# A change to a kernel

A Trainium2 kernel in raw Bass. Each change is traced through the code before it is run; then its result is given, and at the end why.

## The inputs

From the reference program:

~~~python
D_MODEL = 2048
BATCH = 1
SEQ = 256
DEPTH = 1
MIX_WIDTH = D_MODEL
POOL_WIDTH = MIX_WIDTH // 2
POOL_WINDOWS = (2, 4, 8, 16)
POOL_GROUP = POOL_WIDTH // len(POOL_WINDOWS)
FOX_WIDTH = MIX_WIDTH - POOL_WIDTH
FOX_HEADS = 8
FOX_HEAD_DIM = FOX_WIDTH // FOX_HEADS
Q_BLOCK = 128
IN_COLS = POOL_WIDTH + 3 * FOX_WIDTH + FOX_HEADS
N_MEM = 256
XATTN_HEADS = 4
XATTN_HEAD_DIM = D_MODEL // XATTN_HEADS
PEER_HEADS = 8
PEER_KEYS = 128
PEER_EXPERTS = PEER_KEYS * PEER_KEYS
PEER_QUERY_DIM = 256
PEER_HALF = PEER_QUERY_DIM // 2
PEER_TOPK = 16
PEER_TOKEN_CHUNK = 128
EPS = 1e-6
kernel_name = "hymba_pool_fox_peer_layer"
_drawn_inputs = setup_inputs
def setup_inputs(seed: int = 0) -> dict:
    key = jax.random.key(seed)
    ks = jax.random.split(key, 24)
    n = jax.random.normal
    D = D_MODEL
    f32 = jnp.float32
    return {
        "x": n(ks[0], (BATCH, SEQ, D), f32),
        "mem": n(ks[1], (BATCH, N_MEM, D), f32),
        "mix_norm": 1.0 + 0.05 * n(ks[2], (DEPTH, D), f32),
        "w_in": n(ks[3], (DEPTH, D, IN_COLS), f32) * D ** -0.5,
        "b_forget": 3.0 + 0.1 * n(ks[4], (DEPTH, FOX_HEADS), f32),
        "pool_w": n(ks[5], (DEPTH, len(POOL_WINDOWS), POOL_GROUP, POOL_GROUP), f32) * POOL_GROUP ** -0.5,
        "pool_scale": 1.0 + 0.1 * n(ks[6], (DEPTH, POOL_WIDTH), f32),
        "w_out": n(ks[7], (DEPTH, MIX_WIDTH, D), f32) * MIX_WIDTH ** -0.5,
        "xattn_norm": 1.0 + 0.05 * n(ks[8], (DEPTH, D), f32),
        "mem_norm": 1.0 + 0.05 * n(ks[9], (DEPTH, D), f32),
        "xattn_wq": n(ks[10], (DEPTH, D, D), f32) * D ** -0.5,
        "xattn_wk": n(ks[11], (DEPTH, D, D), f32) * D ** -0.5,
        "xattn_wv": n(ks[12], (DEPTH, D, D), f32) * D ** -0.5,
        "xattn_wo": n(ks[13], (DEPTH, D, D), f32) * D ** -0.5,
        "peer_norm": 1.0 + 0.05 * n(ks[14], (DEPTH, D), f32),
        "peer_wq": n(ks[15], (DEPTH, D, PEER_HEADS * PEER_QUERY_DIM), f32) * D ** -0.5,
        "peer_sub_keys": n(ks[16], (DEPTH, PEER_HEADS, 2, PEER_KEYS, PEER_HALF), f32) * PEER_HALF ** -0.5,
        "peer_u": n(ks[17], (DEPTH, PEER_EXPERTS, D), f32) * D ** -0.5,
        "peer_v": n(ks[18], (DEPTH, PEER_EXPERTS, D), f32) * 0.3,
        "final_norm": 1.0 + 0.05 * n(ks[19], (D,), f32),
    }
def setup_inputs(seed=0):
    import zlib
    import numpy as np
    out = dict(_drawn_inputs(seed))
    spreads = {}
    factors = {'b_forget': 24.424, 'xattn_norm': 5.683, 'mem_norm': 4.429, 'peer_norm': 6.705}
    for name, (base, spread) in spreads.items():
        noise = np.random.default_rng([zlib.crc32(name.encode()), seed]).standard_normal(out[name].shape)
        drawn = base * np.exp(spread * noise) if base else spread * noise
        out[name] = __import__('jax').numpy.asarray(drawn.astype(out[name].dtype))
    for name, factor in factors.items():
        out[name] = (out[name] * factor).astype(out[name].dtype)
    return out
~~~

## The kernel

This version passes the check below. Parts that the changes do not touch are left out, as marked.

~~~python
import concourse.bass as bass
from concourse import mybir
from contextlib import ExitStack
class Steps:
    def __init__(self, engine, semaphore, passed=None):
        self.engine, self.semaphore, self.passed, self.n = engine, semaphore, passed, 0
    def __call__(self, instruction, apart=False):
        instruction.then_inc(self.semaphore, 1)
        self.n, self.steps = self.n + 1, self.steps + 1
        self.engine.wait_ge(self.semaphore, self.n)
        if apart:
            self.engine.sem_inc(self.passed, 1)
# ... lines 13 to 23 left out
):
    F32, F32R, BF16, U32 = mybir.dt.float32, mybir.dt.float32r, mybir.dt.bfloat16, mybir.dt.uint32
    ALU, ACT, AX = mybir.AluOpType, mybir.ActivationFunctionType, mybir.AxisListType
    P = 128
    S, D = x.shape[1], x.shape[2]
    TT = S // P
    KT = D // P
    PW = pool_scale.shape[1]
# ... lines 32 to 38 left out
    PH = peer_sub_keys.shape[1]
    KEYS = peer_sub_keys.shape[3]
    TOP = 16
    EPS = 1e-6
    LOW, MASKED = -3.0e38, -1.0e30
    assert TT == 2 and FD == P and XT == 4 and KEYS == P and S == mem.shape[1]
    CW, KC = 512, 2
    CH = KT // KC
    RING = 4
    HALF = CH // 2
    CT = CW // P
    assert HALF == RING
    ITEMS = {}
    at = 0
    for name, cols in (("in", PW + 3 * (D - PW)), ("k", D), ("v", D), ("out", D), ("q", D), ("o", D), ("peer", D)):
        ITEMS[name] = (at, cols // CW)
        at += cols // CW
    LAST = at - 1
# ... lines 57 to 61 left out
    KB = 1024
    at_h, at_t1, at_t2 = base, base + 16 * KB, base + 48 * KB
    at_k, at_v, at_f = base + 80 * KB, base + 96 * KB, base + 120 * KB
    at_raw, at_split, at_small = base + 140 * KB, base + 156 * KB, base + 188 * KB
    small = [at_small]
    def put(name, shape, dt, offset=None):
        size = 4 if dt != BF16 else 2
        for n in shape[1:]:
            size *= n
        if offset is None:
            offset, small[0] = small[0], small[0] + (size + 31) // 32 * 32
        return nc.alloc_sbuf_tensor_at(name, shape, dt, offset=offset)
    h = put("h", [P, TT, D], F32, at_h)
# ... lines 75 to 80 stand in the diff
    inv = put("inv", [P, len(WINDOWS), S], F32, at_t2 + 8 * KB)
    diff = put("diff", [P, len(WINDOWS) * GT, S], F32, at_t2 + 12 * KB)
    sel = put("sel", [FH, FH, P], F32, at_t2 + 20 * KB)
    sel_r = put("sel_r", [FH, FH, P], F32R, at_t2 + 24 * KB)
    cum = put("cum", [FH, S], F32, at_t2 + 28 * KB)
    cum_hi = put("cum_hi", [FH, S], F32R, at_t2 + 29 * KB)
# ... lines 87 to 96 left out
    scores = put("scores", [P, TT, PH * 2 * KEYS], F32, at_v)
# ... lines 98 to 109 left out
    pq = put("pq", [P, 2, CT, S], F32, at_f)
# ... lines 111 to 123 left out
    G_MIX, G_MEM, G_X, G_PEER, G_POOL = 0, KT, 2 * KT, 3 * KT, 4 * KT
# ... lines 125 to 129 left out
    rstd = put("rstd", [P, TT], F32)
# ... lines 131 to 157 left out
    idx_u = put("idx_u", [P, 2, TOP], U32)
    idx_v = put("idx_v", [P, 2, TOP], U32)
# ... lines 160 to 165 left out
    w_q_r, w_o_r, w_peer_r = rows(xattn_wq), rows(xattn_wo), rows(peer_wq)
    u_rows, v_rows = peer_u.rearrange("o n d -> (o n) d"), peer_v.rearrange("o n d -> (o n) d")
    with ExitStack() as ctx:
        acc = ctx.enter_context(nc.psum_tensor("acc", [P, 2, 2, CW], F32))
        misc = ctx.enter_context(nc.psum_tensor("misc", [P, 4, CW], F32))
        def sem(name):
            return ctx.enter_context(nc.semaphore(name))
        mem_landed, small_landed, pool_landed = sem("mem_landed"), sem("small_landed"), sem("pool_landed")
        sk_landed, pgain_landed, fgain_landed, out_landed = sem("sk_landed"), sem("pgain_landed"), sem("fgain_landed"), sem("out_landed")
# ... lines 175 to 181 stand in the diff
        normed_ready = [sem(f"normed_ready{t}") for t in range(TT)]
        tr_ready, tr_hi, tr_lo = sem("tr_ready"), sem("tr_hi"), sem("tr_lo")
        f_done, fa_ready, fl_ready, cum_ready = sem("f_done"), sem("fa_ready"), sem("fl_ready"), sem("cum_ready")
        diff_ready, poolT_done = sem("diff_ready"), sem("poolT_done")
        qk_done, qk_read, fneg_ready, fexp_done, fp_ready = sem("qk_done"), sem("qk_read"), sem("fneg_ready"), sem("fexp_done"), sem("fp_ready")
        pT_done, pT_copied, fo_done, fo_hi, fo_lo = sem("pT_done"), sem("pT_copied"), sem("fo_done"), sem("fo_hi"), sem("fo_lo")
        h_copied = sem("h_copied")
# ... lines 189 to 195 stand in the diff
        dot_done, gelu_done, wts_ready, diag_ready, v_used = sem("dot_done"), sem("gelu_done"), sem("wts_ready"), sem("diag_ready"), sem("v_used")
        y_gained, y_rstd = sem("y_gained"), sem("y_rstd")
        y_done, y_added, y_squared, y_var, y_root, y_ready = sem("y_done"), sem("y_added"), sem("y_squared"), sem("y_var"), sem("y_root"), sem("y_ready")
        dve_step, act_step, pool_step, passed = sem("dve_step"), sem("act_step"), sem("pool_step"), sem("passed")
        x_squared, table_ready, zero_ready, v_added, y_scaled = sem("x_squared"), sem("table_ready"), sem("zero_ready"), sem("v_added"), sem("y_scaled")
# ... lines 201 to 204 left out
        HW = CW // 2
        WKC = KC * CW // HW
        FIRST = ITEMS["peer"][0]
        def head_chunk(slot, kt, col, width):
            at = kt * HW + col
            return slot[:, at // CW, at % CW:at % CW + width]
        def xo_bank(u):
            return acc[:, 1, u % 2, :] if u % 4 < 2 else misc[:, u % 4, :]
        PAIRS = KT // 2
# ... lines 214 to 223 stand in the diff
        def _(sp):
            def item(n, w, i, first=False, chunks=range(CH)):
                for j in chunks:
                    if not (first and j < RING):
                        sp.wait_ge((lo_even, lo_odd)[j % 2], n * HALF + (j // 2 - 1))
                    sp.dma_start(raw[:, j % RING, :, :],
                                 w[:, j * KC:(j + 1) * KC, bass.ts(i, CW)]).then_inc(raw_landed[j % RING], 16)
            for t in range(TT):
                sp.dma_start(h[:, t, :], x[0, t * P:(t + 1) * P, :]).then_inc(x_landed[t], 16)
            n0, _ = ITEMS["in"]
# ... lines 234 to 245 left out
            for name, w in (("k", w_k_r), ("v", w_v_r), ("out", w_out_r), ("q", w_q_r)):
                n0, items = ITEMS[name]
                with sp.Fori(0, items) as i:
                    item(i + n0, w, i)
            n0, items = ITEMS["o"]
            item(n0, w_o_r, 0, chunks=range(HALF))
            sp.wait_ge(xpT_done, XH)
            sp.dma_start(skraw[:, :, :], peer_sub_keys[0].rearrange("h c k d -> k (h c) d")).then_inc(sk_landed, 16)
            item(n0, w_o_r, 0, chunks=range(HALF, CH))
            sp.wait_ge(xo_done, 2 * XH)
            sp.dma_start(peer_gain[:, :], peer_norm[0:1, :].to_broadcast([P, D])).then_inc(pgain_landed, 16)
# ... lines 257 to 269 stand in the diff
                for half in range(2):
                    sp.wait_ge((y_scaled, y_ready)[half], c + 1)
                    cols = slice(half * D // 2, (half + 1) * D // 2)
                    sp.dma_start(out[0, c * P:(c + 1) * P, cols], y_out[:, c, cols]).then_inc(out_landed, 16)
            sp.wait_ge(out_landed, 16 * 2 * TT)
        @block.gpsimd
        def _(pool):
# ... lines 277 to 280 left out
            def low_parts(n, half, chunks=None):
                for j in chunks or range(half * HALF, half * HALF + HALF, 2):
                    pool.wait_ge(hi_done, n * CH + (j + 1))
                    nc.gpsimd.tensor_tensor(w_lo[:, j % RING, :, :], raw[:, j % RING, :, :],
                                            w_hi[:, j % RING, :, :].bitcast(F32), ALU.subtract).then_inc(lo_even, 1)
# ... lines 286 to 297 left out
                           allow_small_or_imprecise_dtypes=True).then_inc(consts, 1)
            step(nc.gpsimd.iota(inv[:, 0, :], pattern=[[1, S]], base=1, channel_multiplier=0,
                                allow_small_or_imprecise_dtypes=True))
# ... lines 301 to 309 stand in the diff
                nc.gpsimd.indirect_dma_start(
                    out=u_ring[:, k % 4, :], out_offset=None, in_=u_rows,
                    in_offset=bass.IndirectOffsetOnAxis(ap=idx_u[:, q, k:k + 1], axis=0)).then_inc(u_landed[k % 4], 16)
            def gather_v(g, q, k, fresh=False):
                if not (fresh and k < 4):
                    wait_apart(pool, v_used, g * TOP + (k - 3))
                nc.gpsimd.indirect_dma_start(
                    out=v_ring[:, k % 4, :], out_offset=None, in_=v_rows,
                    in_offset=bass.IndirectOffsetOnAxis(ap=idx_v[:, q, k:k + 1], axis=0)).then_inc(v_landed[k % 4], 16)
            def period(p, q):
                pool.wait_ge(routed, p + 1)
                pool.wait_ge(idx_v_ready, p)
# ... lines 322 to 345 stand in the diff
            pool.wait_ge(idx_v_ready, GROUPS)
            for k in range(TOP):
                if k - 4 in BY_DVE:
                    pool.wait_ge(v_added, BY_DVE.index(k - 4) + 1)
                elif k >= 4:
# ... lines 351 to 357 left out
        def _(act):
            def high_parts(n, half, first=False, chunks=None):
                for j in chunks or range(half * HALF, half * HALF + HALF):
                    act.wait_ge(raw_landed[j % RING], n * (2 * 16) + 16 * (j // RING + 1))
                    if not first:
                        act.wait_ge(chunk_used, n * CH + (j - RING + 1))
                    nc.scalar.activation(w_hi[:, j % RING, :, :], raw[:, j % RING, :, :], ACT.Copy).then_inc(hi_done, 1)
# ... lines 365 to 372 left out
            def pair_hi(pair, bank, hi, kt, gain):
                act.wait_ge(tr_ready, pair + 1)
                for kk in range(2):
                    ins = nc.scalar.activation(hi[:, bass.ds(kt + kk, 1), :], misc[:, bank, kk * S:(kk + 1) * S], ACT.Copy,
                                               scale=gains[:, bass.ds(kt + (gain + kk), 1)])
# ... lines 378 to 427 left out
            for p in range(PAIRS):
                act.wait_ge(tr_ready, PAIR0["mem"] + p + 1)
                for kk in range(2):
                    ins = nc.scalar.activation(t2_hi[:, 2 * p + kk, :], misc[:, p % 4, kk * S:(kk + 1) * S], ACT.Copy,
                                               scale=gains[:, G_MEM + 2 * p + kk:G_MEM + 2 * p + kk + 1])
                ins.then_inc(tr_hi, 1)
            n0, _ = ITEMS["k"]
# ... lines 435 to 437 left out
            for f in range(FH):
                if f == FH // 2:
                    high_parts(n0 + 1, 1)
                for t in range(TT):
                    part = foxs[:, f, t * P:(2 * t + 1) * P]
# ... lines 443 to 455 left out
            n0, items = ITEMS["v"]
# ... lines 457 to 459 left out
            def turn_hi(pair0, i, hi, gain):
                for p in range(2):
                    pair_hi(pair0 + 2 * i + p, 2 * (i % 2) + p, hi, 4 * i + 2 * p, gain)
            def residual_items(name, hi, gain, pair0, squares0):
                n0, items = ITEMS[name]
                for i in range(items):
# ... lines 466 to 472 stand in the diff
            def x_exps(i):
                q = i % 2
                for t in range(TT):
                    act.wait_ge(xneg_ready, i * TT + t + 1)
                    nc.scalar.activation(xp[:, i, t, :], misc[:, 2 * q + t, 0:S], ACT.Exp, bias=xneg[:, q, t:t + 1],
                                         scale=xfac[:, t:t + 1], accum_out=xsum[:, q, t:t + 1]).then_inc(xexp_done, 1)
            residual_items("out", t2_hi, G_X, PAIR0["h1"], 4)
            n0, items = ITEMS["q"]
            for i in range(items):
# ... lines 482 to 484 left out
                else:
                    turn_hi(PAIR0["h1"], ITEMS["out"][1] - 1, t2_hi, G_X)
                    root(3)
                high_parts(n0 + i + 1, 0)
            x_exps(XH - 1)
            for u in range(2 * XH):
# ... lines 491 to 503 stand in the diff
                                     accum_out=exp_sum[:, 0:1]).then_inc(gexp_done, 1)
            def diagonals(g, q, ks=range(TOP), fresh=False):
                act.wait_ge(wts_ready, g + 1)
                for k in ks:
                    if not fresh:
                        act.wait_ge(v_used, g * TOP + (k - 3))
                    nc.scalar.activation(diag[:, k % 4, :], ident[:, :], ACT.Copy, scale=wts[:, q, k:k + 1]).then_inc(diag_ready, 1)
            def gelu(g, q, c):
                act.wait_ge(dot_done, g * TOP + TOP)
                nc.scalar.activation(acts[:, q, :], dots[:, q, :], ACT.Gelu, scale=rstd[:, c:c + 1]).then_inc(gelu_done, 1)
            def period(p, q, c, second=False, last=False):
                if second:
                    diagonals(p - 1, 1 - q, range(4), fresh=True)
                if not last:
                    gate_exp(p + 1)
                diagonals(p - 1, 1 - q, range(4 if second else 0, TOP))
                gelu(p, q, c)
            def finish(c):
                for i in range(4):
# ... lines 523 to 525 left out
                    nc.scalar.activation(junk[:, i % 2, :], y_sum[:, c, i * CW:(i + 1) * CW], ACT.Square,
                                         accum_out=sq[:, c, i:i + 1]).then_inc(y_squared, 1)
                act.wait_ge(y_var, c + 1)
                nc.scalar.activation(rt[:, c:c + 1], ss[:, c:c + 1], ACT.Sqrt).then_inc(y_root, 1)
# ... lines 530 to 539 stand in the diff
                act.wait_ge(rstd_ready, 4)
                for t in range(TT):
# ... lines 542 to 555 stand in the diff
            period(1, 1, 0, second=True)
            for c in range(TT):
                with act.Fori(c * PH // 2 + 1 - c, (c + 1) * PH // 2 - c) as b:
                    period(b * 2, 0, c)
                    period(b * 2 + 1, 1, c)
# ... lines 561 to 570 left out
        def _(dve):
            step = Steps(dve, dve_step, passed=passed)
            def low_parts(n, half, chunks=None):
                for j in chunks or range(half * HALF + 1, half * HALF + HALF, 2):
                    dve.wait_ge(hi_done, n * CH + (j + 1))
                    nc.vector.tensor_tensor(w_lo[:, j % RING, :, :], raw[:, j % RING, :, :],
                                            w_hi[:, j % RING, :, :].bitcast(F32), ALU.subtract).then_inc(lo_odd, 1)
# ... lines 578 to 728 left out
            def fox_low(f):
                kt = PW // P + f
# ... lines 731 to 745 left out
            n0, items = ITEMS["v"]
# ... lines 747 to 753 left out
            def turn_lo(pair0, i, hi, lo, gain):
                for p in range(2):
                    pair_lo(tr_hi, pair0 + 4 + 2 * i + p + 1, 2 * (i % 2) + p, hi, lo, 4 * i + 2 * p, gain)
            def residual_items(name, hi, lo, gain, pair0):
# ... lines 758 to 774 stand in the diff
                        step(nc.vector.tensor_tensor(hn[:, :, i * CW:(i + 1) * CW], hs[:, i % 2, :, :],
                                                     peer_gain[:, i * CW:(i + 1) * CW].unsqueeze(1).to_broadcast([P, TT, CW]), ALU.mult))
            def x_max(i):
                q = i % 2
                for t in range(TT):
                    dve.wait_ge(xs_done, i * TT + t + 1)
                    step(nc.vector.tensor_reduce(xmax[:, q, t:t + 1], misc[:, 2 * q + t, 0:S], AX.X, ALU.max))
                    nc.vector.tensor_scalar(xneg[:, q, t:t + 1], xmax[:, q, t:t + 1], xfac[:, t:t + 1], -1.0,
                                            ALU.mult, ALU.mult).then_inc(xneg_ready, 1)
# ... lines 784 to 791 left out
            n0, items = ITEMS["q"]
# ... lines 793 to 818 left out
                x_turned(hd)
            for u in range(2 * XH - 4, 2 * XH):
# ... lines 821 to 837 stand in the diff
                    for row in rows[:-1]:
                        op(*row)
                    step(op(*rows[-1]), apart=apart)
                each(lambda values, left, maxima, places: nc.vector.max(maxima[:, 0:8], values), True)
                for values, left, maxima, places in rows:
                    nc.vector.max_index(places[:, 0:8], maxima[:, 0:8], values)
# ... lines 844 to 855 stand in the diff
                nc.vector.tensor_scalar(neg_best[:, :], best[:, 0:1], -1.0, None, ALU.mult).then_inc(nbest_ready, 1)
                nc.vector.tensor_scalar(ab[:, 0, :], pos[:, :], 4, None, ALU.logical_shift_right)
                step(nc.vector.tensor_scalar(ab[:, 1, :], pos[:, :], TOP - 1, None, ALU.bitwise_and))
                step(nc.vector.tensor_tensor(hot[:, :, :, :].rearrange("p a k i -> p (a k) i"),
                                             ab[:, :, :].rearrange("p a k -> p (a k)").unsqueeze(2).to_broadcast([P, 2 * TOP, TOP]),
                                             iota[:, :].unsqueeze(1).to_broadcast([P, 2 * TOP, TOP]), ALU.is_equal))
                step(nc.vector.tensor_tensor(hot[:, :, :, :], hot[:, :, :, :],
                                             top_at[:, :, :].unsqueeze(2).to_broadcast([P, 2, TOP, TOP]), ALU.mult))
                step(nc.vector.tensor_reduce(picked[:, :, :], hot[:, :, :, :], AX.X, ALU.add))
                nc.vector.scalar_tensor_tensor(idx_u[:, q, :], picked[:, 0, :], float(KEYS), picked[:, 1, :],
                                               ALU.mult, ALU.add).then_inc(routed, 1)
            def gates(g, q):
                dve.wait_ge(gexp_done, g + 1)
                step(nc.vector.reciprocal(exp_rec[:, :], exp_sum[:, :]))
                step(nc.vector.tensor_scalar(gate[:, q, :], exps[:, :], exp_rec[:, 0:1], None, ALU.mult))
            ROUTE_STEPS = 1 + 4 + 1 + 4 + 4 + 2
            def weights(g, q, fresh=False):
                dve.wait_ge(gelu_done, g + 1)
                if not fresh:
                    dve.wait_ge(diag_ready, g * TOP - (TOP - 1))
                nc.vector.tensor_tensor(wts[:, q, :], acts[:, q, :], gate[:, q, :], ALU.mult).then_inc(wts_ready, 1)
            def dot_products(g, q, c, ks, first=False):
                for k in ks:
                    dve.wait_ge(u_landed[k % 4], g * (16 * TOP // 4) + 16 * (k // 4 + 1))
                    if not (first and k == 0):
# ... lines 881 to 900 stand in the diff
                    dve.wait_ge(y_done, 1)
                else:
                    dve.wait_ge(v_landed[k % 4], GROUPS * (16 * TOP // 4))
                for i in range(4):
                    cols = slice(i * CW, (i + 1) * CW)
# ... lines 906 to 916 left out
                nc.vector.tensor_scalar(ss[:, c:c + 1], ss[:, c:c + 1], 1.0 / D, EPS, ALU.mult, ALU.add).then_inc(y_var, 1)
                dve.wait_ge(y_root, c + 1)
                nc.vector.reciprocal(rstd[:, c:c + 1], rt[:, c:c + 1]).then_inc(y_rstd, 1)
                dve.wait_ge(y_rstd, c + 1)
                nc.vector.scalar_tensor_tensor(y_out[:, c, D // 2:D], y_sum[:, c, D // 2:D], rstd[:, c:c + 1], final_gain[:, D // 2:D],
                                               ALU.mult, ALU.mult).then_inc(y_ready, 1)
            def two_periods(b, c, next_c, last=False):
                head = b * 2 - c * PH
# ... lines 925 to 960 stand in the diff
                two_periods(i + 1, 0, 0)
            step.leave(HB - 2)
            two_periods(HB - 1, 0, 1)
            with dve.Fori(0, HB - 1) as i:
# ... lines 965 to 982 left out
        def _(pe):
            def chunk_ready(n, j):
                pe.wait_ge((lo_even, lo_odd)[j % 2], n * HALF + (j // 2 + 1))
            def products(n, q, hi, lo, turned, between={}, ready=None):
# ... lines 987 to 1073 left out
            n0, items = ITEMS["k"]
            products(n0, 0, t2_hi, t2_lo, True, ready=(tr_lo, PAIRS + 4),
                     between={j: lambda j=j: [normed_pair(p, PAIRS + 1) for p in (4 + 2 * j, 5 + 2 * j)] for j in range(2)})
# ... lines 1077 to 1098 left out
            n0, items = ITEMS["v"]
            with pe.Fori(0, items // 2) as b:
                for q in range(2):
                    products(b * 2 + (n0 + q), q, t2_hi, t2_lo, False)
            pe.wait_ge(fo_lo, FH)
            def turn(name, pair0, i):
# ... lines 1105 to 1111 stand in the diff
                for p in range(4):
                    for a in range(4):
                        ins = nc.tensor.transpose(misc[:, p, a * P:(a + 1) * P], skraw[:, 4 * p + a, :], ident[:, :])
                    ins.then_inc(skT_done, 1)
            def residual_items(name, hi, lo, pair0, ready=None, first={}):
                n0, items = ITEMS[name]
                for i in range(items):
                    products(n0 + i, i % 2, hi, lo, False, ready=None if i else ready,
                             between={HALF - 1: lambda: turn(name, pair0, i - 1)} if i else first)
# ... lines 1121 to 1155 left out
            n0, items = ITEMS["q"]
            for i in range(items):
                products(n0 + i, i % 2, t2_hi, t2_lo, True, ready=None if i else (tr_lo, PAIR0["h1"] + 4),
                         between={HALF - 1: (lambda: x_scores(i - 1)) if i else (lambda: turn("out", PAIR0["h1"], ITEMS["out"][1] - 1))})
            x_turn(0)
            x_scores(XH - 1)
            x_turn(1)
            for hd in range(XH):
                x_values(hd)
# ... lines 1165 to 1211 stand in the diff
                banks = [misc[:, n, :] for n in range(4)] if c == 0 else [acc[:, n // 2, n % 2, :] for n in range(4)]
                for o in banks:
                    nc.tensor.matmul(o, zeros[:, 0:P], zeros[:, :], start=True, stop=False)
                with pe.Fori(c * PH, (c + 1) * PH - c) as g:
                    for k in range(TOP):
                        pe.wait_ge(v_landed[k % 4], g * (16 * TOP // 4) + 16 * (k // 4 + 1))
# ... lines 1218 to 1252 left out
~~~

## The check

Each version is built for the chip and then run in the instruction-level simulator with its race detector on. The run must end, and the outputs must be finite and agree with the reference within bounds. A version can fail by a data race, a semaphore race, a deadlock, NaN or inf, wrong values, a read of memory that it has not written, or a refusal by the build. The simulator fills memory that was never written with NaN and refuses most reads of bytes that still belong to an earlier tile.

## Change 1, to the kernel above

~~~diff
--- before.py
+++ after.py
@@ -75,6 +75,9 @@
     t1_hi, t1_lo = put("t1_hi", [P, KT, S], F32R, at_t1), put("t1_lo", [P, KT, S], F32R, at_t1 + 16 * KB)
     t2_hi, t2_lo = put("t2_hi", [P, KT, S], F32R, at_t2), put("t2_lo", [P, KT, S], F32R, at_t2 + 16 * KB)
     raw = put("raw", [P, RING, KC, CW], F32, at_raw)
+    SLOTS = 3 * RING
+    praw = put("praw", [P, SLOTS, KC, CW], F32, at_raw)
+    t2f = put("t2f", [P, KT, S], F32, at_t2)
     w_hi = put("w_hi", [P, RING, KC, CW], F32R, at_split)
     w_lo = put("w_lo", [P, RING, KC, CW], F32R, at_split + 16 * KB)
     poolw = put("poolw", [P, len(WINDOWS), GT, GT * P], F32, at_t2)
@@ -175,7 +178,8 @@
         x_landed = [sem(f"x_landed{t}") for t in range(TT)]
         raw_landed = [sem(f"raw_landed{s}") for s in range(RING)]
         hi_done, lo_even, lo_odd, chunk_used = sem("hi_done"), sem("lo_even"), sem("lo_odd"), sem("chunk_used")
-        acc_free, half_read = sem("acc_free"), sem("half_read")
+        acc_free, head_done, head_read = sem("acc_free"), sem("head_done"), sem("head_read")
+        peer_landed, peer_used = [sem(f"peer_landed{s}") for s in range(SLOTS)], sem("peer_used")
         consts, gains_T, gains_ready, wf_hi_done, wf_ready = sem("consts"), sem("gains_T"), sem("gains_ready"), sem("wf_hi_done"), sem("wf_ready")
         inv_ready = sem("inv_ready")
         squares, var_ready, root_ready, rstd_ready = sem("squares"), sem("var_ready"), sem("root_ready"), sem("rstd_ready")
@@ -189,7 +193,7 @@
         xs_done, xneg_ready, xexp_done, xp_ready = sem("xs_done"), sem("xneg_ready"), sem("xexp_done"), sem("xp_ready")
         xpT_done, xpT_copied, xo_done, xo_hi, xo_lo = sem("xpT_done"), sem("xpT_copied"), sem("xo_done"), sem("xo_hi"), sem("xo_lo")
         skT_done, skT_copied, ps_done = sem("skT_done"), sem("skT_copied"), sem("ps_done")
-        first_scores, scores_ready = sem("first_scores"), sem("scores_ready")
+        first_scores, second_scores, scores_ready = sem("first_scores"), sem("second_scores"), sem("scores_ready")
         u_landed = [sem(f"u_landed{s}") for s in range(4)]
         v_landed = [sem(f"v_landed{s}") for s in range(4)]
         routed, idx_v_ready, nbest_ready, gexp_done = sem("routed"), sem("idx_v_ready"), sem("nbest_ready"), sem("gexp_done")
@@ -214,10 +218,8 @@
         PAIR0 = {"x": 0, "mem": PAIRS, "h1": 2 * PAIRS, "h2": 3 * PAIRS}
         BY_DVE = [2, 5, 8, 11, 12, 13, 14, 15]
         BY_PE = [k for k in range(TOP) if k not in BY_DVE]
-        E0 = ITEMS["peer"][0]
-        EARLY = [(None, range(0, 4)), ((E0 + 1, 0, (2,)), ()), ((E0 + 1, 1, (HALF,)), range(4, 7)), ((E0 + 1, 1, (HALF + 2,)), ()),
-                 ((E0 + 2, 0, (0,)), range(7, 10)), ((E0 + 2, 0, (2,)), ()), ((E0 + 2, 1, (HALF,)), range(10, 11)),
-                 ((E0 + 2, 1, (HALF + 2,)), range(11, 13)), ((E0 + 3, 0), range(13, 16)), ((E0 + 3, 1), ())]
+        PC = CH * ITEMS["peer"][1]
+        AHEAD = 12
         def score_batch(b):
             return (b * HW, HW) if b < 2 else ((b - 1) * CW, CW)
         @block.sync
@@ -257,13 +259,20 @@
             with sp.Fori(1, items) as i:
                 item(i + n0, w_o_r, i)
             n0, items = ITEMS["peer"]
-            for j in range(CH):
-                sp.wait_ge((lo_even, lo_odd)[j % 2], n0 * HALF + (j // 2 - 1))
-                kt = j % HALF * WKC
-                sp.dma_start(raw[:, j % RING, :, :].rearrange("p k (a c) -> p (k a) c", c=HW),
-                             w_peer_r[:, kt:kt + WKC, j // HALF * HW:(j // HALF + 1) * HW]).then_inc(raw_landed[j % RING], 16)
-            with sp.Fori(1, items) as i:
-                item(i + n0, w_peer_r, i)
+            for c in range(PC):
+                i, j, u = c // CH, c % CH, c % SLOTS
+                if c < RING:
+                    sp.wait_ge((lo_even, lo_odd)[u % 2], n0 * HALF + (u // 2 - 1))
+                elif c < SLOTS:
+                    sp.wait_ge(chunk_used, n0 * CH - HALF + (u % RING + 1))
+                else:
+                    sp.wait_ge(peer_used, c - SLOTS + 1)
+                if i == 0:
+                    kt = j % HALF * WKC
+                    sp.dma_start(praw[:, u, :, :].rearrange("p k (a c) -> p (k a) c", c=HW),
+                                 w_peer_r[:, kt:kt + WKC, j // HALF * HW:(j // HALF + 1) * HW]).then_inc(peer_landed[u], 16)
+                else:
+                    sp.dma_start(praw[:, u, :, :], w_peer_r[:, j * KC:(j + 1) * KC, i * CW:(i + 1) * CW]).then_inc(peer_landed[u], 16)
             sp.wait_ge(scores_ready, items)
             sp.dma_start(final_gain[:, :], final_norm.rearrange("(o d) -> o d", o=1).to_broadcast([P, D])).then_inc(fgain_landed, 16)
             for c in range(TT):
@@ -301,9 +310,10 @@
             for g in range(len(WINDOWS) - 1, -1, -1):
                 step(nc.gpsimd.tensor_scalar(inv[:, g, :], inv[:, 0, :], float(WINDOWS[g]), None, ALU.min))
             pool.sem_inc(inv_ready, 1)
-            with pool.Fori(1, ITEMS["peer"][0]) as n:
+            with pool.Fori(1, ITEMS["peer"][0] - 1) as n:
                 low_parts(n, 1)
                 low_parts(n + 1, 0)
+            low_parts(ITEMS["peer"][0] - 1, 1)
             def gather_u(p, q, k, fresh=False):
                 if not (fresh and k < 4):
                     wait_apart(pool, dot_done, p * TOP + (k - 3))
@@ -322,24 +332,19 @@
                 for k in range(TOP):
                     gather_u(p, q, k)
                     gather_v(p - 1, 1 - q, k)
-            n0, _ = ITEMS["peer"]
-            low_parts(n0, 1)
-            low_parts(n0 + 1, 0, chunks=(0,))
             pool.wait_ge(routed, 1)
-            for part, ks in EARLY:
-                if part is not None:
-                    low_parts(*part)
-                for k in ks:
-                    gather_u(0, 0, k, fresh=True)
+            pool.wait_ge(chunk_used, ITEMS["peer"][0] * CH)
+            for k in range(TOP):
+                gather_u(0, 0, k, fresh=True)
             pool.wait_ge(routed, 2)
-            for k in range(4):
+            for k in range(AHEAD):
                 gather_u(1, 1, k)
             pool.wait_ge(idx_v_ready, 1)
-            pool.wait_ge(chunk_used, LAST * CH + CH)
+            pool.wait_ge(peer_used, PC)
             for k in range(TOP):
                 gather_v(0, 0, k, fresh=True)
-                if k + 4 < TOP:
-                    gather_u(1, 1, k + 4)
+                if k + AHEAD < TOP:
+                    gather_u(1, 1, k + AHEAD)
             with pool.Fori(1, GROUPS // 2) as b:
                 period(b * 2, 0)
                 period(b * 2 + 1, 1)
@@ -466,7 +471,8 @@
                     high_parts(n0 + i, 1)
                     if i:
                         turn_hi(pair0, i - 1, hi, gain)
-                    high_parts(n0 + i + 1, 0)
+                    if n0 + i + 1 < FIRST:
+                        high_parts(n0 + i + 1, 0)
                     act.wait_ge(acc_free, n0 + i + 3)
                     nc.scalar.activation(h[:, :, i * CW:(i + 1) * CW], hs[:, i % 2, :, :], ACT.Copy).then_inc(h_copied, 1)
                     square_sums(lambda t: hs[:, i % 2, t, :], i, i + squares0)
@@ -491,13 +497,10 @@
                 act.wait_ge(xo_done, u + 1)
                 nc.scalar.activation(t1_hi[:, 2 * u:2 * u + 2, :], xo_bank(u).rearrange("p (a s) -> p a s", a=2),
                                      ACT.Copy).then_inc(xo_hi, 1)
-            residual_items("o", t2_hi, G_PEER, PAIR0["h2"], 8)
+            residual_items("o", t2f, G_PEER, PAIR0["h2"], 8)
             n0, items = ITEMS["peer"]
-            turn_hi(PAIR0["h2"], ITEMS["o"][1] - 1, t2_hi, G_PEER)
-            high_parts(n0, 1, chunks=(HALF,))
+            turn_hi(PAIR0["h2"], ITEMS["o"][1] - 1, t2f, G_PEER)
             root(4)
-            high_parts(n0, 1, chunks=range(HALF + 1, CH))
-            high_parts(n0 + 1, 0)
             def gate_exp(g):
                 act.wait_ge(nbest_ready, g + 1)
                 nc.scalar.activation(exps[:, :], best[:, :], ACT.Exp, bias=neg_best[:, 0:1],
@@ -530,10 +533,11 @@
                 act.wait_ge(y_rstd, c + 1)
                 nc.scalar.activation(y_out[:, c, 0:D // 2], y_out[:, c, 0:D // 2], ACT.Copy, scale=rstd[:, c:c + 1]).then_inc(y_scaled, 1)
             def evacuate_queries(i):
-                act.wait_ge(chunk_used, (n0 + i) * CH + CH)
+                act.wait_ge(peer_used, i * CH + CH)
                 if i >= 2:
                     act.wait_ge(ps_done, TT * i)
-                nc.scalar.activation(pq[:, i % 2, :, :], acc[:, i % 2, :, :].rearrange("p b (c s) -> p (b c) s", s=S),
+                cs = slice(0, CT) if i else slice(CT // 2, CT)
+                nc.scalar.activation(pq[:, i % 2, cs, :], acc[:, i % 2, :, :].rearrange("p b (c s) -> p (b c) s", s=S)[:, cs, :],
                                      ACT.Copy).then_inc(acc_free, 1)
             def peer_scores(b):
                 at, width = score_batch(b)
@@ -542,14 +546,20 @@
                     act.wait_ge(ps_done, b * TT + t + 1)
                     ins = nc.scalar.activation(scores[:, t, at:at + width], misc[:, 2 * (b % 2) + t, 0:width], ACT.Copy, scale=rstd[:, t:t + 1])
                 ins.then_inc(scores_ready, 1)
+            act.wait_ge(peer_used, HALF)
+            nc.scalar.activation(pq[:, 0, 0:2, P:S], acc[:, 0, 0, :].rearrange("p (c s) -> p c s", s=S)[:, :, P:S], ACT.Copy).then_inc(head_read, 1)
+            act.wait_ge(rstd_ready, 4)
+            act.wait_ge(ps_done, 2)
+            at, width = score_batch(0)
+            nc.scalar.activation(scores[:, 1, at:at + width], misc[:, 1, 0:width], ACT.Copy, scale=rstd[:, 1:2]).then_inc(second_scores, 1)
             gate_exp(0)
-            for i in range(1, items):
-                high_parts(n0 + i, 1)
-                peer_scores(i)
-                if i < items - 1:
-                    high_parts(n0 + i + 1, 0)
-                    evacuate_queries(i)
+            evacuate_queries(0)
+            peer_scores(1)
+            evacuate_queries(1)
+            peer_scores(2)
             gate_exp(1)
+            evacuate_queries(2)
+            peer_scores(3)
             gelu(0, 0, 0)
             evacuate_queries(items - 1)
             peer_scores(items)
@@ -758,17 +768,19 @@
                 n0, items = ITEMS[name]
                 for i in range(items):
                     low_parts(n0 + i, 1)
-                    if i:
+                    if i and name != "o":
                         turn_lo(pair0, i - 1, hi, lo, gain)
-                    elif name == "o":
+                    elif not i and name == "o":
                         for p in range(4):
                             dve.wait_ge(skT_done, p + 1)
                             nc.vector.tensor_copy(skT[:, 4 * p:4 * p + 4, :], misc[:, p, :].rearrange("p (a s) -> p a s", a=4)).then_inc(skT_copied, 1)
-                    low_parts(n0 + i + 1, 0, chunks=(1,))
+                    if n0 + i + 1 < FIRST:
+                        low_parts(n0 + i + 1, 0, chunks=(1,))
                     dve.wait_ge(chunk_used, (n0 + i) * CH + CH)
                     nc.vector.tensor_tensor(hs[:, i % 2, :, :], acc[:, i % 2, :, :], h[:, :, i * CW:(i + 1) * CW],
                                             ALU.add).then_inc(acc_free, 1)
-                    low_parts(n0 + i + 1, 0, chunks=(3,))
+                    if n0 + i + 1 < FIRST:
+                        low_parts(n0 + i + 1, 0, chunks=(3,))
                     if name == "o":
                         dve.wait_ge(pgain_landed, 16)
                         dve.wait_ge(acc_free, n0 + i + 3)
@@ -821,17 +833,12 @@
                 xo_low(u)
             residual_items("o", t2_hi, t2_lo, G_PEER, PAIR0["h2"])
             n0, items = ITEMS["peer"]
-            turn_lo(PAIR0["h2"], ITEMS["o"][1] - 1, t2_hi, t2_lo, G_PEER)
             reciprocal_root(4, 3 * 4 * TT)
-            low_parts(n0, 1, chunks=(HALF + 1,))
-            dve.wait_ge(chunk_used, n0 * CH + HALF)
-            nc.vector.tensor_copy(pq[:, 0, 0:2, :], acc[:, 0, 0, :].rearrange("p (c s) -> p c s", s=S)).then_inc(half_read, 1)
-            low_parts(n0, 1, chunks=(HALF + 3,))
+            dve.wait_ge(head_done, 1)
+            nc.vector.tensor_copy(pq[:, 0, 0:2, 0:P], acc[:, 0, 0, :].rearrange("p (c s) -> p c s", s=S)[:, :, 0:P]).then_inc(head_read, 1)
             at, width = score_batch(0)
-            for t in range(TT):
-                dve.wait_ge(ps_done, t + 1)
-                ins = nc.vector.tensor_scalar(scores[:, t, at:at + width], misc[:, t, 0:width], rstd[:, t:t + 1], None, ALU.mult)
-            ins.then_inc(first_scores, 1)
+            dve.wait_ge(ps_done, 1)
+            nc.vector.tensor_scalar(scores[:, 0, at:at + width], misc[:, 0, 0:width], rstd[:, 0:1], None, ALU.mult).then_inc(first_scores, 1)
             dve.wait_ge(first_scores, 1)
             def top16(rows):
                 def each(op, apart):
@@ -844,12 +851,10 @@
                 each(lambda values, left, maxima, places: nc.vector.match_replace(left, maxima[:, 0:8], values, LOW), True)
                 each(lambda values, left, maxima, places: nc.vector.max(maxima[:, 8:16], left), True)
                 each(lambda values, left, maxima, places: nc.vector.max_index(places[:, 8:16], maxima[:, 8:16], left), True)
-            def route(g, q, c, head, amid=None):
+            def route(g, q, c, head):
                 step(nc.vector.tensor_copy(cur[:, :, :], scores[:, c, bass.ds(head * (2 * KEYS), 2 * KEYS)].rearrange("p (a k) -> p a k", a=2)),
                      apart=True)
                 top16([(cur[:, a, :], rest[:, a, :], top[:, a, :], top_at[:, a, :]) for a in range(2)])
-                if amid is not None:
-                    amid()
                 step(nc.vector.tensor_tensor(cand[:, :, :], top[:, 0, :].unsqueeze(2).to_broadcast([P, TOP, TOP]),
                                              top[:, 1, :].unsqueeze(1).to_broadcast([P, TOP, TOP]), ALU.add), apart=True)
                 top16([(cand[:, :, :].rearrange("p a b -> p (a b)"), cand_rest[:, :, :].rearrange("p a b -> p (a b)"), best, pos)])
@@ -881,20 +886,17 @@
                         dve.wait_ge(dot_done, g * TOP + k)
                     nc.vector.tensor_tensor_reduce(out=product[:, :], in0=u_ring[:, k % 4, :], in1=hn[:, c, :], scale=1.0, scalar=0.0,
                                                    op0=ALU.mult, op1=ALU.add, accum_out=dots[:, q, k:k + 1]).then_inc(dot_done, 1)
-            def period(g, q, c, next_c, next_head, second=False, last=False):
-                if not second:
-                    for s in range(4):
-                        dve.wait_ge(v_landed[s], g * (16 * TOP // 4) - 16 * TOP // 4)
+            def period(g, q, c, next_c, next_head, last=False):
+                for s in range(4):
+                    dve.wait_ge(v_landed[s], g * (16 * TOP // 4) - 16 * TOP // 4)
                 dve.wait_ge(routed, g + 1)
                 nc.vector.tensor_copy(idx_v[:, q, :], idx_u[:, q, :]).then_inc(idx_v_ready, 1)
-                weights(g - 1, 1 - q, fresh=second)
+                weights(g - 1, 1 - q)
                 dve.wait_ge(wts_ready, g)
-                if second:
-                    dot_products(g, q, c, range(0, 4))
                 if not last:
                     route(g + 1, 1 - q, next_c, next_head)
                     gates(g + 1, 1 - q)
-                dot_products(g, q, c, range(4 if second else 0, TOP))
+                dot_products(g, q, c, range(0, TOP))
             def finish(c):
                 k = TOP - 1
                 if c == 0:
@@ -925,36 +927,26 @@
                 period(b * 2, 0, c, c, head + 1)
                 period(b * 2 + 1, 1, c, next_c, (head + 2) if next_c == c else 0, last=last)
             route(0, 0, 0, 0)
-            low_parts(n0 + 1, 0, chunks=(1,))
             dve.wait_ge(routed, 1)
             nc.vector.tensor_copy(idx_v[:, 0, :], idx_u[:, 0, :]).then_inc(idx_v_ready, 1)
-            dve.wait_ge(chunk_used, n0 * CH + CH)
-            nc.vector.tensor_copy(pq[:, 0, 2:4, :], acc[:, 0, 1, :].rearrange("p (c s) -> p c s", s=S)).then_inc(acc_free, 1)
-            low_parts(n0 + 1, 0, chunks=(3,))
+            dot_products(0, 0, 0, range(0, 4), first=True)
             gates(0, 0)
-            low_parts(n0 + 1, 1, chunks=(HALF + 1,))
-            dot_products(0, 0, 0, range(0, 3), first=True)
-            low_parts(n0 + 1, 1, chunks=(HALF + 3,))
-            dot_products(0, 0, 0, range(3, 4))
-            low_parts(n0 + 2, 0, chunks=(1,))
-            dot_products(0, 0, 0, range(4, 6))
+            dot_products(0, 0, 0, range(4, 8))
             dve.wait_ge(scores_ready, 1)
-            route(1, 1, 0, 1, amid=lambda: low_parts(n0 + 2, 0, chunks=(3,)))
-            low_parts(n0 + 2, 1, chunks=(HALF + 1,))
-            dot_products(0, 0, 0, range(6, 7))
-            low_parts(n0 + 2, 1, chunks=(HALF + 3,))
-            dot_products(0, 0, 0, range(7, 9))
-            low_parts(n0 + 3, 0, chunks=(1,))
-            dot_products(0, 0, 0, range(9, 10))
-            low_parts(n0 + 3, 0, chunks=(3,))
-            dot_products(0, 0, 0, range(10, 12))
-            low_parts(n0 + 3, 1, chunks=(HALF + 1,))
-            dot_products(0, 0, 0, range(12, 13))
-            low_parts(n0 + 3, 1, chunks=(HALF + 3,))
-            dot_products(0, 0, 0, range(13, 16))
+            route(1, 1, 0, 1)
+            dve.wait_ge(routed, 2)
+            nc.vector.tensor_copy(idx_v[:, 1, :], idx_u[:, 1, :]).then_inc(idx_v_ready, 1)
+            dot_products(0, 0, 0, range(8, TOP))
             gates(1, 1)
+            dot_products(1, 1, 0, range(0, 8))
+            weights(0, 0, fresh=True)
+            dve.wait_ge(wts_ready, 1)
+            dot_products(1, 1, 0, range(8, AHEAD))
+            dve.wait_ge(scores_ready, 2)
+            route(2, 0, 0, 2)
+            gates(2, 0)
+            dot_products(1, 1, 0, range(AHEAD, TOP))
             dve.wait_ge(scores_ready, items)
-            period(1, 1, 0, 0, 2, second=True)
             HB = PH // 2
             with dve.Fori(0, HB - 2) as i:
                 step.enter(i, 2 * ROUTE_STEPS)
@@ -1105,7 +1097,7 @@
                 pe.wait_ge(acc_free, ITEMS[name][0] + i + 3)
                 for p in range(2):
                     transposes(None, 2 * (i % 2) + p, lambda t, kk: hs[:, i % 2, t, (2 * p + kk) * P:(2 * p + kk + 1) * P],
-                               tr_lo, pair0 + 4 + 2 * i + p - 3)
+                               tr_hi if name == "o" else tr_lo, pair0 + 4 + 2 * i + p - 3)
             def sub_keys():
                 pe.wait_ge(sk_landed, 16)
                 pe.wait_ge(xo_lo, 2 * XH)
@@ -1165,47 +1157,73 @@
                 if hd + 2 < XH:
                     x_turn(hd + 2)
             residual_items("o", t1_hi, t1_lo, PAIR0["h2"], ready=(xo_lo, 0), first={HALF - 1: sub_keys})
-            def p_scores(b):
-                if b == 0:
-                    pe.wait_ge(half_read, 1)
-                    i, cs = 0, range(0, 2)
-                else:
+            def p_scores(b, ts=range(TT)):
+                if b:
                     i, cs = b - 1, (range(CT) if b > 1 else range(2, CT))
                     pe.wait_ge(acc_free, ITEMS["peer"][0] + i + 3)
+                else:
+                    i, cs = 0, range(0, 2)
                 if b == 2:
                     pe.wait_ge(first_scores, 1)
+                    pe.wait_ge(second_scores, 1)
                 elif b > 2:
                     pe.wait_ge(scores_ready, b - 2)
-                for t in range(TT):
+                for t in ts:
+                    if b == 0:
+                        pe.wait_ge(head_read, t + 1)
                     for c in cs:
                         at = (c - cs[0]) * KEYS
                         ins = nc.tensor.matmul(misc[:, 2 * (b % 2) + t, at:at + KEYS], pq[:, i % 2, c, t * P:(t + 1) * P],
                                                skT[:, i * CT + c, :], start=True, stop=True)
                     ins.then_inc(ps_done, 1)
+            def head_chunks(half, j, cols, first, last):
+                u = half * HALF + j
+                for kk in range(WKC):
+                    kt = j * WKC + kk
+                    for ct in range(2):
+                        ins = nc.tensor.matmul(acc[:, 0, half, ct * S + cols.start:ct * S + cols.stop], head_chunk(praw[:, u], kk, ct * P, P),
+                                               t2f[:, kt, cols], start=first and kt == 0 and ct == 0,
+                                               stop=last and kt == KT - 1 and ct == 1, skip_group_check=True)
+                return ins
             n0, items = ITEMS["peer"]
             pe.wait_ge(acc_free, n0 + 1)
-            for j in range(CH):
-                head, s = j // HALF, j % RING
-                if head == 0:
-                    pe.wait_ge(tr_lo, PAIR0["h2"] + 4 + (j + 1) * WKC // 2)
-                chunk_ready(n0, j)
-                for kk in range(WKC):
-                    kt = j % HALF * WKC + kk
-                    for ct in range(2):
-                        o = acc[:, 0, head, ct * S:(ct + 1) * S]
-                        wh, wl = (head_chunk(w[:, s], kk, ct * P, P) for w in (w_hi, w_lo))
-                        nc.tensor.matmul(o, wh, t2_hi[:, kt, :], start=kt == 0 and ct == 0, stop=False, skip_group_check=True)
-                        nc.tensor.matmul(o, wh, t2_lo[:, kt, :], start=False, stop=False, skip_group_check=True)
-                        ins = nc.tensor.matmul(o, wl, t2_hi[:, kt, :], start=False, stop=kt == KT - 1 and ct == 1, skip_group_check=True)
-                    if j == HALF and kk == 1:
-                        pe.wait_ge(skT_copied, 4)
-                        p_scores(0)
-                ins.then_inc(chunk_used, 1)
+            for j in range(HALF):
+                pe.wait_ge(tr_hi, PAIR0["h2"] + 4 + (j + 1) * WKC // 2)
+                pe.wait_ge(peer_landed[j], 16)
+                ins = head_chunks(0, j, slice(0, P), True, False)
                 if j == 0:
                     turn("o", PAIR0["h2"], ITEMS["o"][1] - 1)
-            products(n0 + 1, 1, t2_hi, t2_lo, True, between={0: lambda: p_scores(1)})
-            products(n0 + 2, 0, t2_hi, t2_lo, True, between={HALF - 1: lambda: p_scores(2)})
-            products(n0 + 3, 1, t2_hi, t2_lo, True, between={HALF - 1: lambda: p_scores(3)})
+            ins.then_inc(head_done, 1)
+            for j in range(HALF):
+                ins = head_chunks(0, j, slice(P, S), False, True)
+                ins.then_inc(peer_used, 1)
+                if j == 0:
+                    pe.wait_ge(skT_copied, 4)
+                    p_scores(0, ts=(0,))
+            for j in range(HALF):
+                pe.wait_ge(peer_landed[HALF + j], 16)
+                ins = head_chunks(1, j, slice(0, S), True, True)
+                ins.then_inc(peer_used, 1)
+                if j == 0:
+                    p_scores(0, ts=(1,))
+            def query_item(i, between):
+                q = i % 2
+                pe.wait_ge(acc_free, n0 + i + 1)
+                for j in range(CH):
+                    c = i * CH + j
+                    pe.wait_ge(peer_landed[c % SLOTS], 16 * (c // SLOTS + 1))
+                    for kk in range(KC):
+                        kt = j * KC + kk
+                        for ct in range(CT):
+                            ins = nc.tensor.matmul(acc[:, q, ct // 2, ct % 2 * S:(ct % 2 + 1) * S], praw[:, c % SLOTS, kk, ct * P:(ct + 1) * P],
+                                                   t2f[:, kt, :], start=kt == 0 and ct % 2 == 0, stop=kt == KT - 1 and ct % 2 == 1,
+                                                   skip_group_check=True)
+                    ins.then_inc(peer_used, 1)
+                    if j == between:
+                        p_scores(i)
+            query_item(1, 0)
+            query_item(2, HALF - 1)
+            query_item(3, HALF - 1)
             p_scores(4)
             pe.wait_ge(scores_ready, items)
             for c in range(TT):
~~~

### Trace

1. The hunks, in order.
- New aliases: `praw` [P,12,2,512] F32 at `at_raw`, and `t2f` F32 over `t2_hi`.
- `half_read` is dropped. `head_done`, `head_read`, `peer_landed[0..11]`, `peer_used` and `second_scores` are added. `PC` = 32, `AHEAD` = 12.
- SP: 32 unrolled peer DMAs into `praw` slot `c % 12`.
- Pool: `low_parts` ends at item 27, gathers are reordered, and new waits `chunk_used` and `peer_used` appear.
- ACT: no `high_parts` for peer items, "o" pairs go to `t2f`, and ACT now copies `pq[:,0,0:2,P:S]`, `scores[:,1]` and evacuation 0.
- DVE: no `turn_lo` for "o", no peer `low_parts`, copies `pq[:,0,0:2,0:P]`, prologue reordered.
- PE: `turn("o")` waits on `tr_hi`. Head 0 is split by token columns inside `acc[:,0,0]`, and `query_item` uses plain F32 matmuls.

2. Constants. Items: in 0–7, k 8–11, v 12–15, out 16–19, q 20–23, o 24–27, peer 28–31. `CH` = 8, `HALF` = 4, `HW` = 256, `WKC` = 4, `PAIR0["h2"]` = 24. A slot is 2·512·4 = 4096 bytes, so `praw` spans 140–188 KB: slots 0–3 are `raw`, 4–7 are `w_hi`, 8–11 are `w_lo`. It ends exactly at `at_small`, so no new space is taken.

3. Are `praw` slots overwritten too early?
- c=0 waits for `lo_even` ≥ 111 = 27·4+3, which is chunk j=4 of item 27, the last user of raw slot 0. c=3 waits for `lo_odd` ≥ 112, which is j=7. Each low part waited on `hi_done`, so ACT's read of the slot is also covered.
- Pool's loop runs n=1..26, then `low_parts(27, 1)`, so `lo_even` reaches 112.
- c=4 and c=8 wait for `chunk_used` ≥ 221 = 27·8+5, which is j=4, ring slot 0. c=7 and c=11 wait for 224.
- c=12 waits for `peer_used` ≥ 1, raised by the last matmul of the second pass over slot 0. The Trainium skill (TensorE: Matmul & The Clock Gate) states that matmuls start and end in program order, so the first pass is finished too.
- c=31 waits for 20, the use of c=19 in slot 7.
- PE waits `16 * (c // SLOTS + 1)` on per-slot semaphores: 16 for c=8, 32 for c=12, 48 for c=31. The counts match.

4. Is `t2f` written under its own name before it is read? `turn_hi(..., t2f, ...)` covers i=0,1,2 inside `residual_items` and i=3 after it, giving kt 0–15. PE waits for `tr_hi` ≥ 30, 32, 34, 36 for j=0..3, matching kt 4j..4j+3. The value 36 needs `turn("o", ..., 3)`, which PE issues at j=0, so no cycle forms. F32 operands from SBUF are legal for the matmul, and the outputs are at most 256 columns.

5. `turn("o")` on `tr_hi`. For i=2, p=0 the wait is 24+4+4−3 = 29, ACT's read of h2 pair 0 in bank 0. ACT is now the only reader of the h2 pairs, so this suffices. For i=0 the value 25 no longer covers DVE's h1 `pair_lo` reads. Those are tied in through `ready=(tr_lo, PAIR0["h1"] + 4)` in `products`, whose body is left out. No printed wait needs `tr_lo` above 28.

6. Accumulation bits in `acc[:,0,0]`. The only `start=True` is j=0, kt=0, ct=0 of the first pass, which clears the bits of the whole bank. Columns 256–383 (ct=1), and later 128–255 and 384–511, find clear bits, overwrite, and then accumulate. The transposes and score matmuls in between go to `misc` banks. The sums are right.

7. Does DVE's new `pq` copy meet PE in one bank? `acc` is [P,2,2,512] F32, so `acc[:,0,0,:]` is one 2 KiB bank.
- PE: `ins.then_inc(head_done, 1)`, followed directly by `head_chunks(0, j, slice(P, S), False, True)` with j=0. That is 8 matmuls into columns 128–255 and 384–511 of `acc[:,0,0]`, on all 128 partitions. No wait stands between them.
- DVE: `dve.wait_ge(head_done, 1)`, then `tensor_copy(pq[:, 0, 0:2, 0:P], acc[:, 0, 0, :]...[:, :, 0:P])`, which reads columns 0–127 and 256–383 of the same bank on all partitions.
- PE's first `pe.wait_ge(head_read, t + 1)` sits in `p_scores(0, ts=(0,))`, after the j=0 matmuls have been issued. DVE does not wait on `peer_used` ≥ 1.

The Trainium skill (PSUM — Partial Sum Buffer) states that a TensorE write and a VectorE read on one bank and quadrant collide even at disjoint columns, and that guarding must go by bank. DVE is released by the `head_done` increment, PE goes on without a wait, and nothing orders them against each other. Chunks j=1..3 come after the `head_read` wait and are ordered, but j=0 is not. This is a PSUM bank conflict.

8. `head_read` has two producers; can ACT's increment meet the wait for 1? ACT first waits for `peer_used` ≥ 4, which PE raises only after passing `head_read` ≥ 1. DVE's increment is therefore always first. ACT's read of bank `acc[:,0,0]` overlaps only with PE writes to `acc[:,0,1]`, a different bank.

9. Score banks.
- `p_scores(0)` writes `misc` banks 0 and 1 after `tr_hi` ≥ 36. DVE reads bank 0 at `ps_done` ≥ 1 and ACT reads bank 1 at `ps_done` ≥ 2.
- Batch 2 reuses those banks behind `first_scores` and `second_scores`.
- `acc_free` stands at 30 after item 27. Evacuations 0..3 give 31..34. `p_scores(1)` waits for 31, `query_item(2)` for 31, `query_item(3)` for 32 and `p_scores(4)` for 34.
- Bank `acc[:,0,0]` is rewritten in item 2 after PE has seen `head_read` ≥ 2.

These waits hold.

10. Is there a cycle in the prologue?
- DVE dots (0, 0..3) need only the gathers behind `routed` ≥ 1 and `chunk_used` ≥ 224; dots (0, 4..7) also stand behind `gates(0, 0)`.
- `scores_ready` 1 needs `gate_exp(0)`, evacuation 0 and `ps_done` 4, none of which waits on later DVE work.
- `gate_exp(1)` follows `route(1)`. `gelu(0)` follows dots 8–15, and `weights(0)` follows `gelu(0)`.
- `route(2)` reads columns 512–767, which belong to batch 2 at `scores_ready` ≥ 2.
- `gates(2, 0)` needs `gate_exp(2)` in ACT's second period, behind `wts_ready` 1, which is already raised.
- Dots (1, 12..15) need Pool past `peer_used` ≥ 32, and PE reaches that without any of these dots.
- `idx_v_ready` is 2 before Pool's `period(2)`, and `gate[:,0]` is rewritten after `wts_ready` ≥ 1.

Every wait is met. The addresses of `u_ring`, `v_ring` and `diag` are left out.

11. Weighing. Slot reuse, counts, accumulation and liveness show no fault on printed lines, and no printed operand is illegal. The one fault found is in step 7: PE's j=0 second-pass matmuls and DVE's copy touch bank `acc[:,0,0]` with no ordering on any schedule. It comes at the start of the peer phase, before anything later could fail. The forecast is a data race in the form of a PSUM bank conflict.

Verdict before the run: it fails with a data race (chance of passing: 14 in 100).

### Result

The version failed with a data race.

~~~text
PsumBankConflict: PSUM bank conflict (core 0): DVE READ(acc) and the earlier PE WRITE(acc) both use PSUM bank 0, partitions 0-31, and nothing orders them: the earlier instruction is PE instruction #4449 and engine DVE is only synchronized with PE instructions through #4441.
Prior Instruction I-9427 :  PE Matmult out=[dt.float32@acc_set+384:[[2048, 128], [1, 128]]] in=[dt.float32@t2f_56_set+896:[[4096, 128], [1, 128]], dt.float32@praw_55_set+896:[[12288, 128], [1, 128]]] start_tensor_calc=False stop_tensor_calc=False tile_size=(128, 128) tile_position=(0, 0)  update:S[peer_used]++1
Current Instruction I-3559 : DVE TensorCopy wait:S[head_done]>=1 out=[dt.float32@pq_91_set:[[2048, 128], [256, 2], [1, 128]]] in=[dt.float32@acc_set:[[2048, 128], [256, 2], [1, 128]]]  update:S[head_read]++1
~~~

## Trying a fix

Step 7 found this: PE #4449, updating `peer_used` at `acc` +384, is the eighth second-pass matmul after #4441, which raises `head_done`; DVE's copy uses bank 0 too. PE must wait for DVE's `head_read` before that pass, keeping the token split and banks.

~~~diff
--- before.py
+++ after.py
@@ -1195,4 +1195,5 @@
                     turn("o", PAIR0["h2"], ITEMS["o"][1] - 1)
             ins.then_inc(head_done, 1)
+            pe.wait_ge(head_read, 1)
             for j in range(HALF):
                 ins = head_chunks(0, j, slice(P, S), False, True)
~~~

The wait puts DVE's whole read before PE's next write to that bank. DVE's copy needs only `head_done` and work PE already fed, so no cycle forms. ACT's `head_read` increment still follows `peer_used` at 4, hence follows the new wait. ACT's own read of the bank precedes item 2. The main risk is a second fault that this one hid, such as reading the still open accumulation group or an alias in left-out lines. Chance of passing: 82 in 100.

The patched version passed the check.

The run confirms that the added wait removes the conflict in the simulator; the patched version was not run on a chip. It cures the fault and keeps the token split, but gives up the overlap of DVE's copy with the j=0 matmuls of the second pass. "PE must wait" before that pass is too strong even with the banks kept: DVE's copy could instead wait for `peer_used` ≥ 1, because PE issues no further matmul to that bank until it has passed its `head_read` wait in `p_scores(0, ts=(0,))`. The argument that no cycle forms also rested on the left-out body of `reciprocal_root`, which DVE runs before its copy; the patched run ended without a deadlock. The feared open accumulation group drew no complaint and left the outputs within bounds.

## Why change 1 failed

The rule that decides the case is in the Trainium skill (PSUM — Partial Sum Buffer): two engines on one bank and quadrant collide even at disjoint columns. In the passing kernel DVE's copy waited on `chunk_used` while PE moved on to the other bank, `acc[:, 0, head, ...]`, so the copy never met a PE write to its own bank. That page reports status 1004 and wrong read data, so on a chip the copy can bring wrong values into `pq` whenever it overlaps those matmuls in time.

The trace in hindsight. Step 7 decided it. Step 5 rested on the left-out body of `products`, and step 10 on the left-out addresses of `u_ring`, `v_ring` and `diag`. The failing run stopped before the peer gathers and settles nothing there; the patched version leaves those waits unchanged and passes the simulator. Step 6's single `start=True` across both passes also stands in the patched version, which ran to an end with outputs within bounds. The trace named no second fault.

To carry over. When a matmul group is split by columns so that another engine can read the first part early, check which PSUM bank the remaining matmuls write. If it is the same bank and the accesses share a 32-partition quadrant, a wait must order the read against them, or the parts need separate banks.
